# Last chunk of the final down projection finished, normalised and stored in two column halves

A Trainium2 kernel in raw Bass, reviewed for correctness before it was run.

## The reference

~~~python
import jax, jax.numpy as jnp
from jax import lax
import numpy as np
D_MODEL = 1024
BATCH = 1
SEQ = 512
DEPTH = 2
N_MIXERS = 2
SSD_EXPAND = 2
D_INNER = SSD_EXPAND * D_MODEL
HEAD_DIM = 64
N_SSD_HEADS = D_INNER // HEAD_DIM
N_SSD_GROUPS = 4
HEADS_PER_GROUP = N_SSD_HEADS // N_SSD_GROUPS
D_STATE = 128
SSD_CONV = 4
CHUNK = 128
D_XBC = D_INNER + 2 * N_SSD_GROUPS * D_STATE
D_IN_PROJ = D_INNER + D_XBC + N_SSD_HEADS
DT_MIN = 1e-3
DT_MAX = 1e-1
A_MIN = 1.0
A_MAX = 16.0
POOL_WINDOWS = (2, 4, 8, 16)
N_POOL_GROUPS = len(POOL_WINDOWS)
POOL_GROUP_DIM = D_MODEL // N_POOL_GROUPS
D_FF = 2816
FFN_CONV = 3
EPS = 1e-6
kernel_name = 'hybrid_ssd_pool_convffn_trunk'
def rms_norm(x, w):
    xf = x.astype(jnp.float32)
    xf = xf * lax.rsqrt(jnp.mean(xf * xf, axis=-1, keepdims=True) + EPS)
    return (xf * w.astype(jnp.float32)).astype(x.dtype)
def causal_depthwise_conv(x, w, b):
    k = w.shape[0]
    y = lax.conv_general_dilated(x, w[:, None, :].astype(x.dtype), window_strides=(1,),
                                 padding=[(k - 1, 0)],
                                 dimension_numbers=('NWC', 'WIO', 'NWC'),
                                 feature_group_count=x.shape[-1])
    return y + b.astype(x.dtype)
def segsum_decay(a_cum):
    q = a_cum.shape[-1]
    mask = jnp.tril(jnp.ones((q, q), dtype=bool))
    diff = a_cum[..., :, None] - a_cum[..., None, :]
    return jnp.exp(jnp.where(mask, diff, -jnp.inf))
def ssd_chunked(xh, dt, a, bm, cm):
    b, l, h, p = xh.shape
    g, n = bm.shape[2], bm.shape[3]
    r = h // g
    nc = l // CHUNK
    xf = xh.astype(jnp.float32).reshape(b, nc, CHUNK, g, r, p)
    dtc = dt.reshape(b, nc, CHUNK, g, r)
    bc = bm.astype(jnp.float32).reshape(b, nc, CHUNK, g, n)
    cc = cm.astype(jnp.float32).reshape(b, nc, CHUNK, g, n)
    a_dt = jnp.moveaxis(dtc * a.reshape(g, r), 2, -1)
    a_cum = jnp.cumsum(a_dt, axis=-1)
    xdt = xf * dtc[..., None]
    decay = segsum_decay(a_cum)
    cb = jnp.einsum('bclgn,bcsgn->bcgls', cc, bc)
    y_diag = jnp.einsum('bcgls,bcgrls,bcsgrp->bclgrp', cb, decay, xdt)
    decay_to_end = jnp.exp(a_cum[..., -1:] - a_cum)
    states = jnp.einsum('bcsgn,bcgrs,bcsgrp->bcgrpn', bc, decay_to_end, xdt)
    chunk_decay = jnp.exp(a_cum[..., -1])
    def step(carry, inp):
        st, dec = inp
        return carry * dec[..., None, None] + st, carry
    h0 = jnp.zeros((b, g, r, p, n), jnp.float32)
    _, prev = lax.scan(step, h0, (jnp.moveaxis(states, 1, 0), jnp.moveaxis(chunk_decay, 1, 0)))
    prev = jnp.moveaxis(prev, 0, 1)
    y_off = jnp.einsum('bclgn,bcgrpn,bcgrl->bclgrp', cc, prev, jnp.exp(a_cum))
    return (y_diag + y_off).reshape(b, l, h, p)
def ssd_mixer(u, w_in, conv_w, conv_b, dt_bias, a_log, d_skip, norm_w, w_out):
    b, l, _ = u.shape
    zxbcdt = u @ w_in.astype(u.dtype)
    z, xbc, dt = jnp.split(zxbcdt, [D_INNER, D_INNER + D_XBC], axis=-1)
    xbc = jax.nn.silu(causal_depthwise_conv(xbc, conv_w, conv_b))
    xs, bm, cm = jnp.split(xbc, [D_INNER, D_INNER + N_SSD_GROUPS * D_STATE], axis=-1)
    xh = xs.reshape(b, l, N_SSD_HEADS, HEAD_DIM)
    bm = bm.reshape(b, l, N_SSD_GROUPS, D_STATE)
    cm = cm.reshape(b, l, N_SSD_GROUPS, D_STATE)
    dt = jax.nn.softplus(dt.astype(jnp.float32) + dt_bias.astype(jnp.float32))
    a = -jnp.exp(a_log.astype(jnp.float32))
    y = ssd_chunked(xh, dt, a, bm, cm)
    y = y + d_skip.astype(jnp.float32)[:, None] * xh.astype(jnp.float32)
    y = y.reshape(b, l, D_INNER) * jax.nn.silu(z.astype(jnp.float32))
    yg = y.reshape(b, l, N_SSD_GROUPS, D_INNER // N_SSD_GROUPS)
    yg = yg * lax.rsqrt(jnp.mean(yg * yg, axis=-1, keepdims=True) + EPS)
    y = (yg.reshape(b, l, D_INNER) * norm_w.astype(jnp.float32)).astype(u.dtype)
    return y @ w_out.astype(u.dtype)
def pool_mixer(u, w_pool, scale):
    b, l, d = u.shape
    uf = u.astype(jnp.float32)
    cs = jnp.pad(jnp.cumsum(uf, axis=1), ((0, 0), (1, 0), (0, 0)))
    pos = jnp.arange(1, l + 1, dtype=jnp.float32)[None, :, None]
    groups = []
    for k, w in enumerate(POOL_WINDOWS):
        cg = cs[..., k * POOL_GROUP_DIM:(k + 1) * POOL_GROUP_DIM]
        lagged = jnp.pad(cg, ((0, 0), (w - 1, 0), (0, 0)))[:, :l]
        mean = (cg[:, 1:] - lagged) / jnp.minimum(pos, float(w))
        groups.append(mean - uf[..., k * POOL_GROUP_DIM:(k + 1) * POOL_GROUP_DIM])
    mixed = jnp.stack(groups, axis=2)
    out = jnp.einsum('blgc,gcd->blgd', mixed, w_pool.astype(jnp.float32)).reshape(b, l, d)
    return (out * scale.astype(jnp.float32)).astype(u.dtype)
def conv_ffn(u, w_up, conv_w, conv_b, w_down):
    h = u @ w_up.astype(u.dtype)
    h = causal_depthwise_conv(h, conv_w, conv_b)
    gate, val = jnp.split(h, 2, axis=-1)
    return (jax.nn.silu(gate) * val) @ w_down.astype(u.dtype)
def setup_inputs(seed: int = 0) -> dict:
    key = jax.random.key(seed)
    ks = jax.random.split(key, 24)
    n_ssd = (DEPTH + N_MIXERS - 1) // N_MIXERS
    n_pool = DEPTH // N_MIXERS
    nrm = jax.random.normal
    x = nrm(ks[0], (BATCH, SEQ, D_MODEL), jnp.float32)
    ssd_w_in = nrm(ks[1], (n_ssd, D_MODEL, D_IN_PROJ), jnp.float32) * D_MODEL ** -0.5
    ssd_conv_w = nrm(ks[2], (n_ssd, SSD_CONV, D_XBC), jnp.float32) * SSD_CONV ** -0.5
    ssd_conv_b = nrm(ks[3], (n_ssd, D_XBC), jnp.float32) * 0.01
    u = jax.random.uniform(ks[4], (n_ssd, N_SSD_HEADS), jnp.float32)
    dt0 = jnp.exp(u * (np.log(DT_MAX) - np.log(DT_MIN)) + np.log(DT_MIN))
    ssd_dt_bias = dt0 + jnp.log(-jnp.expm1(-dt0))
    ssd_a_log = jnp.log(jax.random.uniform(ks[5], (n_ssd, N_SSD_HEADS), jnp.float32, A_MIN, A_MAX))
    ssd_d = 1.0 + 0.1 * nrm(ks[6], (n_ssd, N_SSD_HEADS), jnp.float32)
    ssd_norm_w = 1.0 + 0.1 * nrm(ks[7], (n_ssd, D_INNER), jnp.float32)
    ssd_w_out = nrm(ks[8], (n_ssd, D_INNER, D_MODEL), jnp.float32) * D_INNER ** -0.5
    pool_w = nrm(ks[9], (n_pool, N_POOL_GROUPS, POOL_GROUP_DIM, POOL_GROUP_DIM), jnp.float32) * POOL_GROUP_DIM ** -0.5
    pool_scale = 1.0 + 0.1 * nrm(ks[10], (n_pool, D_MODEL), jnp.float32)
    ffn_w_up = nrm(ks[11], (DEPTH, D_MODEL, 2 * D_FF), jnp.float32) * D_MODEL ** -0.5
    ffn_conv_w = nrm(ks[12], (DEPTH, FFN_CONV, 2 * D_FF), jnp.float32) * FFN_CONV ** -0.5
    ffn_conv_b = nrm(ks[13], (DEPTH, 2 * D_FF), jnp.float32) * 0.01
    ffn_w_down = nrm(ks[14], (DEPTH, D_FF, D_MODEL), jnp.float32) * D_FF ** -0.5
    norm_mix_pre = 1.0 + 0.1 * nrm(ks[15], (DEPTH, D_MODEL), jnp.float32)
    norm_mix_post = 1.0 + 0.1 * nrm(ks[16], (DEPTH, D_MODEL), jnp.float32)
    norm_ffn_pre = 1.0 + 0.1 * nrm(ks[17], (DEPTH, D_MODEL), jnp.float32)
    norm_ffn_post = 1.0 + 0.1 * nrm(ks[18], (DEPTH, D_MODEL), jnp.float32)
    return {'x': x, 'ssd_w_in': ssd_w_in, 'ssd_conv_w': ssd_conv_w, 'ssd_conv_b': ssd_conv_b,
            'ssd_dt_bias': ssd_dt_bias, 'ssd_a_log': ssd_a_log, 'ssd_d': ssd_d,
            'ssd_norm_w': ssd_norm_w, 'ssd_w_out': ssd_w_out, 'pool_w': pool_w,
            'pool_scale': pool_scale, 'ffn_w_up': ffn_w_up, 'ffn_conv_w': ffn_conv_w,
            'ffn_conv_b': ffn_conv_b, 'ffn_w_down': ffn_w_down, 'norm_mix_pre': norm_mix_pre,
            'norm_mix_post': norm_mix_post, 'norm_ffn_pre': norm_ffn_pre,
            'norm_ffn_post': norm_ffn_post}
def reference(x, ssd_w_in, ssd_conv_w, ssd_conv_b, ssd_dt_bias, ssd_a_log, ssd_d,
              ssd_norm_w, ssd_w_out, pool_w, pool_scale, ffn_w_up, ffn_conv_w, ffn_conv_b,
              ffn_w_down, norm_mix_pre, norm_mix_post, norm_ffn_pre, norm_ffn_post):
    for i in range(DEPTH):
        j = i // N_MIXERS
        h = rms_norm(x, norm_mix_pre[i])
        if i % N_MIXERS == 0:
            mix = ssd_mixer(h, ssd_w_in[j], ssd_conv_w[j], ssd_conv_b[j], ssd_dt_bias[j],
                            ssd_a_log[j], ssd_d[j], ssd_norm_w[j], ssd_w_out[j])
        else:
            mix = pool_mixer(h, pool_w[j], pool_scale[j])
        x = x + rms_norm(mix, norm_mix_post[i])
        f = conv_ffn(rms_norm(x, norm_ffn_pre[i]), ffn_w_up[i], ffn_conv_w[i], ffn_conv_b[i],
                     ffn_w_down[i])
        x = x + rms_norm(f, norm_ffn_post[i])
    return x
_drawn_inputs = setup_inputs
def setup_inputs(seed=0):
    import zlib
    import numpy as np
    out = dict(_drawn_inputs(seed))
    spreads = {}
    factors = {'ssd_conv_b': 4.5, 'ffn_conv_b': 5.133}
    for name, (base, spread) in spreads.items():
        noise = np.random.default_rng([zlib.crc32(name.encode()), seed]).standard_normal(out[name].shape)
        drawn = base * np.exp(spread * noise) if base else spread * noise
        out[name] = __import__('jax').numpy.asarray(drawn.astype(out[name].dtype))
    for name, factor in factors.items():
        out[name] = (out[name] * factor).astype(out[name].dtype)
    return out
~~~

## The kernel before

This version passed the check below.

Parts that the change does not touch are left out, as marked.

~~~python
from contextlib import ExitStack
import concourse.bass as bass
from concourse import mybir
F32 = mybir.dt.float32
F32R = mybir.dt.float32r
ALU = mybir.AluOpType
ACT = mybir.ActivationFunctionType
P = 128
EPS = 1e-6
POOL_WINDOWS = (2, 4, 8, 16)
EDGE = 16
def hybrid_trunk(nc, x, ssd_w_in, ssd_conv_w, ssd_conv_b, ssd_dt_bias, ssd_a_log, ssd_d, ssd_norm_w,
                 ssd_w_out, pool_w, pool_scale, ffn_w_up, ffn_conv_w, ffn_conv_b, ffn_w_down,
                 norm_mix_pre, norm_mix_post, norm_ffn_pre, norm_ffn_post, out):
    T, D = x.shape[1:]
    DB = D // P
    NCH = T // P
    HALF = T // 2
    D_INNER = ssd_w_out.shape[1]
    IB = D_INNER // P
    HEADS = ssd_a_log.shape[1]
    G = 4
    HPG = HEADS // G
    HD = D_INNER // HEADS
    D_XBC = ssd_conv_w.shape[2]
    CB = D_XBC // P
    SSD_TAPS = ssd_conv_w.shape[1]
    D_FF = ffn_w_down.shape[1]
    FB = D_FF // P
    FFN_TAPS = ffn_conv_w.shape[1]
    QPG = IB // G
    OFF = [(0, 1), (0, 2), (0, 3), (1, 2), (1, 3), (2, 3)]
    assert (T, DB, NCH, IB, HPG, HD, CB, FB) == (512, 8, 4, 16, 8, 64, 24, 22)
    SLAB = 2 * D
    BC_SLABS = (CB - IB) // 2
    X_SLABS = IB // 2
    Z_SLABS = IB // 2
    OUT_SLABS = IB // 2
    UP_SLABS = FB
    DOWN_SLABS = FB // 2
    S_BC = 0
    S_X = S_BC + BC_SLABS
    S_Z = S_X + 1
    S_OUT = S_X + X_SLABS + Z_SLABS
    S_UP = [S_OUT + OUT_SLABS, 0]
    S_DOWN = [S_UP[0] + UP_SLABS, 0]
    S_POOL = S_DOWN[0] + DOWN_SLABS
# ... lines 48 to 57 left out
    ROWS = {}
# ... lines 59 to 63 left out
    PAR_ROWS = at
    PAR_TILES = (PAR_ROWS + P - 1) // P
# ... lines 66 to 79 left out
    with ExitStack() as ctx:
        def sb(name, shape, dt=F32, scope=ctx):
            return scope.enter_context(nc.sbuf_tensor(name, shape, dt))
        def sem(name):
            return ctx.enter_context(nc.semaphore(name))
        bank = ctx.enter_context(nc.psum_tensor("bank", [P, 8, T], F32))
# ... lines 86 to 105 left out
        KB = 256
# ... lines 107 to 110 left out
        with ExitStack() as scope:
# ... lines 112 to 120 left out
            SM = [P, NCH, HEADS]
# ... lines 122 to 150 left out
            wdt_raw = sb("wdt_raw", [P, DB, HEADS], scope=scope)
            wdt_hi = sb("wdt_hi", [P, DB, HEADS], F32R, scope=scope)
            wdt_lo = sb("wdt_lo", [P, DB, HEADS], F32R, scope=scope)
        ac_dram = nc.dram_tensor("ac_dram", (HEADS, T), F32, kind="Internal").ap()
        slab_in = [sem("slab_in0"), sem("slab_in1")]
        hi_ready, lo_ready = sem("hi_ready"), sem("lo_ready")
        pool_scaled = sem("pool_scaled")
        blk_done, dt_mm, z_done = sem("blk_done"), sem("dt_mm"), sem("z_done")
        rows_used, f_done = sem("rows_used"), sem("f_done")
        consts, consts_step, win_ready = sem("consts"), sem("consts_step"), sem("win_ready")
        params_in, heads_loaded = sem("params_in"), sem("heads_loaded")
        par_T, par_ready = sem("par_T"), sem("par_ready")
        x_in = [sem(f"x_in{c}") for c in range(NCH)]
        pre_in, post_in, second_in = sem("pre_in"), sem("post_in"), sem("second_in")
        f_sq, f_rms, f_rr, t_ready, x_new = sem("f_sq"), sem("f_rms"), sem("f_rr"), sem("t_ready"), sem("x_new")
        x_sq, x_rms, x_rr, xn_ready = sem("x_sq"), sem("x_rms"), sem("x_rr"), sem("xn_ready")
        tr_done, h_hi_ready, h_ready = sem("tr_done"), sem("h_hi_ready"), sem("h_ready")
        out_stored = sem("out_stored")
        wdt_in, wdt_hi_ready, wdt_ready = sem("wdt_in"), sem("wdt_hi_ready"), sem("wdt_ready")
        dt_feat_ready, dt_T = sem("dt_feat_ready"), sem("dt_T")
        dt_vec, dt_act, cum_ready, end_ready = sem("dt_vec"), sem("dt_act"), sem("cum_ready"), sem("end_ready")
        ac_rows_mm, ac_rows_ready, ac_stored = sem("ac_rows_mm"), sem("ac_rows_ready"), sem("ac_stored")
        rows_in, fs_in = [sem("rows_in0"), sem("rows_in1")], [sem("fs_in0"), sem("fs_in1")]
        conv_tap, conv_part, conv_done, conv_silu = sem("conv_tap"), sem("conv_part"), sem("conv_done"), sem("conv_silu")
        cb_mm, diag_ready, off_ready = sem("cb_mm"), sem("diag_ready"), sem("off_ready")
        x_tok_mm, xdt_ready, xde_ready = sem("x_tok_mm"), sem("xdt_ready"), sem("xde_ready")
        diff_ready, relu_ready, exp_ready, m_ready = sem("diff_ready"), sem("relu_ready"), sem("exp_ready"), sem("m_ready")
        fs_ready, yo_mm, yd_mm, gate_ready = sem("fs_ready"), sem("yo_mm"), sem("yd_mm"), sem("gate_ready")
        y_step, y_done = sem("y_step"), sem("y_done")
        ysq_ready, ysq_added, sum_mm = sem("ysq_ready"), sem("ysq_added"), sem("sum_mm")
        grms_ready, grr_ready, spread_mm, gs_ready = sem("grms_ready"), sem("grr_ready"), sem("spread_mm"), sem("gs_ready")
        yn_ready, y_hi_ready, y_ready = sem("yn_ready"), sem("y_hi_ready"), sem("y_ready")
        gate_silu, u_ready, act_hi_ready, act_ready = sem("gate_silu"), sem("u_ready"), sem("act_hi_ready"), sem("act_ready")
        PRIMED = {
            "vector": [u_ready, act_ready],
        }
        def prime(eng, name):
# ... lines 188 to 192 left out
        def by_cols(tile):
            return tile[:].rearrange("p (k n) -> p k n", n=2 * P)
        def by_rows(tile):
            return tile[:].rearrange("p (k n) -> p k n", n=D)
        def by_group(tile):
            return tile[:].rearrange("p (g k n) -> p g k n", g=G, k=2)
        def chunked(ap, n=P):
            return ap.rearrange("p (c l) -> p c l", l=n)
        def cs(c):
            return slice(c * P, (c + 1) * P)
        ASIDE = {S_UP[0]: 0, S_UP[0] + 1: 1, S_POOL: 0, S_UP[1]: 1}
        def w_parts(n, i=0):
            if isinstance(i, int) and n + 2 * i in ASIDE:
                return wf_hi[ASIDE[n + 2 * i]], wf_lo[ASIDE[n + 2 * i]]
            return w_hi[n % 2], w_lo[n % 2]
        def load(sp, n, source, view, i=0):
            if n >= 2:
                sp.wait_ge(lo_ready, n - 1 + 2 * i)
            sp.dma_start(view(raw[n % 2]), source).then_inc(slab_in[n % 2], 16)
        def split_hi(act, n, i=0, freed=None):
            act.wait_ge(slab_in[n % 2], 16 * (n // 2 + 1) + 16 * i)
            if freed is not None:
                act.wait_ge(*freed)
            act.activation(w_parts(n, i)[0][:], raw[n % 2][:], ACT.Copy).then_inc(hi_ready, 1)
        def split_lo(dve, n, i=0):
            dve.wait_ge(hi_ready, n + 1 + 2 * i)
            hi, lo = w_parts(n, i)
            dve.tensor_tensor(lo[:], raw[n % 2][:], hi[:].bitcast(F32), ALU.subtract).then_inc(lo_ready, 1)
        def three_passes(pe, dst, wh, wl, xh, xl, first, last, **kw):
            pe.matmul(dst, wh, xh, start=first, stop=False, **kw)
            pe.matmul(dst, wh, xl, start=False, stop=False, **kw)
            return pe.matmul(dst, wl, xh, start=False, stop=last, **kw)
        def block_product(pe, dst, slot, j):
            wh, wl, c = by_cols(w_hi[slot]), by_cols(w_lo[slot]), slice(j * P, (j + 1) * P)
            for k in range(DB):
                mm = three_passes(pe, dst, wh[:, k, c], wl[:, k, c], h_hi[:, k, :], h_lo[:, k, :],
                                  k == 0, k == DB - 1)
            return mm
        def f_view(c):
            return bank[:, 2 * c:2 * c + 2, :].rearrange("p b n -> p (b n)")
        def f_stats_act(act, u, c):
            at = 4 * u + c + 1
            act.wait_ge(f_done, at)
            act.activation(stage[:, c, :], f_view(c), ACT.Square, accum_out=ss_f[:, u, c:c + 1]).then_inc(f_sq, 1)
            act.wait_ge(f_sq, at)
            act.activation(rms_f[:, u, c:c + 1], ss_f[:, u, c:c + 1], ACT.Sqrt, bias=eps[:, 0:1],
                           scale=1.0 / D).then_inc(f_rms, 1)
        def renew_dve(dve, u, c, post, post_ready):
            post_norm_dve(dve, u, c, post, post_ready)
            residual_dve(dve, u, c)
        def post_norm_dve(dve, u, c, post, post_ready):
            at = 4 * u + c + 1
            dve.wait_ge(f_rms, at)
            dve.reciprocal(rr_f[:, u, c:c + 1], rms_f[:, u, c:c + 1]).then_inc(f_rr, 1)
            if c == 0:
                dve.wait_ge(*post_ready)
            dve.wait_ge(f_rr, at)
            dve.scalar_tensor_tensor(stage[:, c, :], f_view(c), rr_f[:, u, c:c + 1], post[:, :], ALU.mult,
                                     ALU.mult).then_inc(t_ready, 1)
        def residual_dve(dve, u, c):
            dve.wait_ge(t_ready, 4 * u + c + 1)
            dve.tensor_tensor(xres[:, c, :], xres[:, c, :], stage[:, c, :], ALU.add).then_inc(x_new, 1)
        def root_table_act(act):
            act.activation(eps[:, 1:2], eps[:, 0:1], ACT.Sqrt)
        def x_stats_act(act, v, c):
            at = 4 * v + c + 1
            if v == 0:
                act.wait_ge(x_in[c], 16)
            else:
                act.wait_ge(x_new, 4 * (v - 1) + c + 1)
            act.activation(stage[:, c, :], xres[:, c, :], ACT.Square, accum_out=ss_x[:, v, c:c + 1]).then_inc(x_sq, 1)
            act.wait_ge(x_sq, at)
            act.activation(rms_x[:, v, c:c + 1], ss_x[:, v, c:c + 1], ACT.Sqrt, bias=eps[:, 0:1],
                           scale=1.0 / D).then_inc(x_rms, 1)
        def scale_dve(dve, v, c, pre, pre_ready):
            at = 4 * v + c + 1
            dve.wait_ge(x_rms, at)
            dve.reciprocal(rr_x[:, v, c:c + 1], rms_x[:, v, c:c + 1]).then_inc(x_rr, 1)
            if c == 0:
                dve.wait_ge(*pre_ready)
            dve.wait_ge(x_rr, at)
            dve.scalar_tensor_tensor(stage[:, c, :], xres[:, c, :], rr_x[:, v, c:c + 1], pre[:, :], ALU.mult,
                                     ALU.mult).then_inc(xn_ready, 1)
        def transposes_pe(pe, v, c):
            pe.wait_ge(xn_ready, 4 * v + c + 1)
# ... lines 278 to 288 left out
        def features_dve(dve, v, c):
            for j in range(2):
                dve.wait_ge(h_hi_ready, 8 * v + 2 * c + j + 1)
                dve.tensor_tensor(h_lo[:, 4 * j:4 * j + 4, cs(c)], chunked(bank[:, 2 * c + j, :]),
                                  h_hi[:, 4 * j:4 * j + 4, cs(c)].bitcast(F32), ALU.subtract).then_inc(h_ready, 1)
        def first_blocks_pe(pe, v, slabs, between):
            for half in range(2):
                ts = slice(half * HALF, (half + 1) * HALF)
# ... lines 297 to 311 left out
        def last_tap(act, slot, source, w, b):
            act.activation(tmp[:, slot, :], bank[:, source, :], ACT.Identity, bias=b, scale=w).then_inc(conv_tap, 1)
        def other_taps(dve, count, part, slot, source, weights):
            dve.wait_ge(conv_tap, count + 1)
            n = len(weights)
            for j, w in enumerate(weights):
# ... lines 318 to 320 left out
                dve.scalar_tensor_tensor(tmp[:, slot, back:], bank[:, source, 0:T - back], w,
                                         tmp[:, slot, back:], ALU.mult, ALU.add
                                         ).then_inc(conv_part if j < n - 1 else conv_done, 1)
        X0 = CB - IB
        BC_BANK = [0, 1, 2, 3, 4, 5, 6, 1]
# ... lines 326 to 337 left out
        def tap_act(act, n):
# ... lines 339 to 341 left out
            if n >= 4:
                act.wait_ge(conv_silu, n - 3 if n < X0 + 2 else n - 1)
            last_tap(act, conv_slot(n), conv_bank(n), col("conv_w", (SSD_TAPS - 1) * CB + xbc_of(n)),
                     col("conv_b", xbc_of(n)))
        def silu_act(act, n):
            act.wait_ge(conv_done, n + 1)
            act.activation(xbc[:, xbc_of(n), :], tmp[:, conv_slot(n), :], ACT.Silu).then_inc(conv_silu, 1)
        def taps_dve(dve, n):
            other_taps(dve, n, 2 * n, conv_slot(n), conv_bank(n),
# ... lines 351 to 353 left out
        DT_STEPS = 16
# ... lines 355 to 357 left out
        def dt_chain_act(act):
# ... lines 359 to 362 left out
            act.wait_ge(dt_act, 2)
            act.activation(e_dt[:], e_dt[:], ACT.Exp, scale=-1.0).then_inc(dt_act, 1)
            act.wait_ge(dt_vec, 2)
            act.activation(l_dt[:], u_dt[:], ACT.Ln).then_inc(dt_act, 1)
# ... lines 367 to 409 left out
        def end_factors_dve(dve):
            dve.wait_ge(dt_act, 7)
            dve.tensor_tensor(end_dt[:, 0:4:3, :], to_end[:, 0:2, :], dt[:, 0:2, :], ALU.mult).then_inc(end_ready, 1)
            dve.tensor_tensor(end_dt[:, 5, :], to_end[:, 2, :], dt[:, 2, :], ALU.mult).then_inc(end_ready, 1)
            dve.wait_ge(end_ready, 1)
            dve.tensor_tensor(end_dt[:, 1:5:3, :], end_dt[:, 0:4:3, :], chunk_decay[:, 1:3, :],
                              ALU.mult).then_inc(end_ready, 1)
            dve.wait_ge(end_ready, 3)
            dve.tensor_tensor(end_dt[:, 2, :], end_dt[:, 1, :], chunk_decay[:, 2, :], ALU.mult).then_inc(end_ready, 1)
        def dt_split_act(act):
            act.wait_ge(wdt_in, 16)
# ... lines 421 to 435 left out
        def dt_sums_pe(pe):
# ... lines 437 to 442 left out
            pe.matmul(bank[:, 2, 0:NCH * HEADS], upper[:], rhs, start=True, stop=True)
            pe.matmul(bank[:, 3, 0:NCH * HEADS], ones[:], rhs, start=True, stop=True).then_inc(cum_ready, 1)
        X_BANK, Z_BANK, TOK_BANK, YO_BANK, YD_BANK = 1, 4, 5, 6, 7
        CB_BANK = [0, 2, 3, 3]
        CB_AT = [0, 0, 0, 2 * P]
        SPREAD_BANK = [0, 0, 0, 3]
# ... lines 449 to 485 left out
        def diag_dve(dve, g):
            dve.wait_ge(cb_mm, g + 1)
            diag = chunked(cb_diag[g % 2][:, :])
            dve.tensor_tensor(diag[:, 0, :], bank[:, 0, 0:P], upper[:], ALU.mult).then_inc(diag_ready, 1)
            dve.tensor_tensor(diag[:, 1, :], bank[:, 2, 0:P], upper[:], ALU.mult).then_inc(diag_ready, 1)
            dve.tensor_tensor(diag[:, 2:4, :], chunked(bank[:, 3, :])[:, 0:3:2, :],
# ... lines 492 to 584 left out
        def decay_act(act, p):
            relu_act(act, p)
            act.wait_ge(relu_ready, p + 1)
            act.activation(decay[:, p % 2, :, :], decay[:, p % 2, :, :], ACT.Exp, scale=-1.0).then_inc(exp_ready, 1)
            act.wait_ge(fs_in[p % 2], 32 * (p // 2 + 1))
            act.activation(from_start[:, p % 2, P:], from_start[:, p % 2, P:], ACT.Exp).then_inc(fs_ready, 1)
# ... lines 591 to 595 left out
        def square_act(act, p):
            act.wait_ge(y_done, p + 1)
            if p % QPG == 0:
                if p:
                    act.wait_ge(sum_mm, p // QPG)
                act.activation(sq_sum[:, :], xbc[:, p, :], ACT.Square).then_inc(ysq_ready, 1)
            else:
                if p > 1:
                    act.wait_ge(ysq_added, squares_added(p))
                act.activation(sq[:, :], xbc[:, p, :], ACT.Square).then_inc(ysq_ready, 1)
        def add_squares_pool(pool, p):
            pool.wait_ge(ysq_ready, p + 1)
            if squares_added(p):
                pool.wait_ge(ysq_added, squares_added(p))
            pool.tensor_tensor(sq_sum[:, :], sq_sum[:, :], sq[:, :], ALU.add).then_inc(ysq_added, 1)
        def rms_act(act, g):
            act.wait_ge(sum_mm, g + 1)
            if g < G - 1:
                act.wait_ge(y_step, 3 * QPG * (g + 1) + 1)
            act.activation(group_ms[:, g, :], bank[:, sum_bank(g), 0:NCH], ACT.Sqrt, bias=eps[:, 0:1],
                           scale=1.0 / (D_INNER // G)).then_inc(grms_ready, 1)
        def group_scale_act(act, g):
            act.wait_ge(spread_mm, g + 1)
# ... lines 619 to 660 left out
        def mask_dve(dve, p):
# ... lines 662 to 664 left out
            dve.tensor_tensor(decay[:, p % 2, :, :], decay[:, p % 2, :, :],
                              cb_diag[g % 2][:, :].unsqueeze(1).to_broadcast([P, 2, T]), ALU.mult).then_inc(m_ready, 1)
        def x_dt_dve(dve, p):
            heads = slice(2 * p, 2 * p + 2)
# ... lines 669 to 672 left out
            dve.tensor_tensor(xdt[:, :].rearrange("p (c h d) -> p c h d", h=2, d=HD), tok,
                              dt[:, :, heads].unsqueeze(3).to_broadcast([P, NCH, 2, HD]),
                              ALU.mult).then_inc(xdt_ready, 1)
            if p:
                dve.wait_ge(yo_mm, p)
            else:
                dve.wait_ge(end_ready, 4)
            for c, i, n in ((0, 0, 3), (1, 3, 2), (2, 5, 1)):
                dve.tensor_tensor(xde[:, i:i + n, :].rearrange("p c (h d) -> p c h d", d=HD),
                                  tok[:, c:c + 1].to_broadcast([P, n, 2, HD]),
                                  end_dt[:, i:i + n, heads].unsqueeze(3).to_broadcast([P, n, 2, HD]),
                                  ALU.mult).then_inc(xde_ready, 1)
        def y_off_dve(dve, p):
            dve.wait_ge(fs_ready, p + 1)
            dve.wait_ge(yo_mm, p + 1)
            dve.tensor_tensor(tmp[:, 3, P:], bank[:, YO_BANK, P:], from_start[:, p % 2, P:],
                              ALU.mult).then_inc(y_step, 1)
        def y_dve(dve, p):
            dve.wait_ge(yd_mm, p + 1)
            dve.scalar_tensor_tensor(tmp[:, 2, :], xbc[:, p, :], d_pair[:, p:p + 1], bank[:, YD_BANK, :],
                                     ALU.mult, ALU.add).then_inc(y_step, 1)
            dve.wait_ge(y_step, 3 * p + 2)
            dve.tensor_tensor(tmp[:, 2, P:], tmp[:, 2, P:], tmp[:, 3, P:], ALU.add).then_inc(y_step, 1)
            dve.wait_ge(y_step, 3 * p + 3)
            dve.wait_ge(gate_ready, p + 1)
            dve.tensor_tensor(xbc[:, p, :], tmp[:, 2, :], gate[:, :], ALU.mult).then_inc(y_done, 1)
        def grr_dve(dve, g):
            dve.wait_ge(grms_ready, g + 1)
            dve.reciprocal(group_ms[:, g, :], group_ms[:, g, :]).then_inc(grr_ready, 1)
        def norm_dve(dve, p):
            dve.wait_ge(gs_ready, p // QPG + 1)
            dve.wait_ge(ysq_ready, p + 1)
            dve.scalar_tensor_tensor(xbc[:, p, :], xbc[:, p, :], col("ssd_norm", p), group_scale[:, :], ALU.mult,
                                     ALU.mult).then_inc(yn_ready, 1)
        def y_lo_dve(dve, s):
            dve.wait_ge(y_hi_ready, s + 1)
            dve.tensor_tensor(y_lo[s % 2][:, :, :], xbc[:, 2 * s:2 * s + 2, :], y_hi[s % 2][:, :, :].bitcast(F32),
                              ALU.subtract).then_inc(y_ready, 1)
        def scan_dve(dve, k):
# ... lines 712 to 734 left out
            if k == IB - 2:
                y_lo_dve(dve, 1)
        def rows_chunk(pe, n, xs, c, first=False, last=False, between=None):
            wh, wl = (by_rows(t) for t in w_parts(n))
            for k, (xh, xl) in enumerate(xs):
                for x, w, start, stop in ((xh, wh, first and k == 0, False), (xh, wl, False, False),
                                          (xl, wh, False, last and k == 1)):
                    for j in range(2):
                        mm = pe.matmul(bank[:, 2 * c + j, :], x[:, cs(c)], w[:, k, j * T:(j + 1) * T],
                                       start=start, stop=stop)
                if between is not None and k == 0:
                    between()
            return mm
        def first_rows(pe, n, xs, banks_read):
            for c in range(NCH):
                if c == 2:
                    pe.wait_ge(*banks_read)
                mm = rows_chunk(pe, n, xs, c, first=True)
            mm.then_inc(rows_used, 1)
        def next_rows(pe, n, xs):
            for c in range(NCH):
                mm = rows_chunk(pe, n, xs, c)
            mm.then_inc(rows_used, 1)
        def last_rows(pe, n, xs, ready, chunk0=None, chunk1=None):
            rows_chunk(pe, n, xs[0], 0)
            rows_chunk(pe, n, xs[0], 1)
            pe.wait_ge(lo_ready, n + 2)
            pe.wait_ge(*ready)
            for c in range(2):
                rows_chunk(pe, n + 1, xs[1], c, last=True).then_inc(f_done, 1)
            rows_chunk(pe, n, xs[0], 2)
            rows_chunk(pe, n + 1, xs[1], 2, last=True).then_inc(f_done, 1)
            if chunk0 is not None:
                chunk0()
            rows_chunk(pe, n, xs[0], 3)
            rows_chunk(pe, n + 1, xs[1], 3, last=True, between=chunk1).then_inc(f_done, 1)
        def out_xs(s):
            return [(y_hi[s % 2][:, k, :], y_lo[s % 2][:, k, :]) for k in range(2)]
        def out_chunk(pe, s, c):
            return rows_chunk(pe, S_OUT + s, out_xs(s), c, first=s == 0)
        def out_open_pe(pe):
            pe.wait_ge(y_step, 3 * IB - 1)
            out_chunk(pe, 0, 3)
            sums_pe(pe, G - 1)
            pe.wait_ge(gate_ready, IB)
            out_chunk(pe, 0, 2)
            spread_pe(pe, G - 1)
            out_chunk(pe, 1, 3)
            pe.wait_ge(gs_ready, G)
            out_chunk(pe, 0, 1).then_inc(rows_used, 1)
            out_chunk(pe, 1, 2)
            out_chunk(pe, 1, 1).then_inc(rows_used, 1)
        def out_pe(pe):
            for s in range(2, OUT_SLABS - 1):
                pe.wait_ge(lo_ready, S_OUT + s + 1)
                pe.wait_ge(y_ready, s + 1)
                if s < OUT_SLABS - 2:
                    next_rows(pe, S_OUT + s, out_xs(s))
                else:
                    last_rows(pe, S_OUT + s, [out_xs(s), out_xs(s + 1)], (y_ready, OUT_SLABS),
                              lambda: transposes_pe(pe, 1, 0), lambda: transposes_pe(pe, 1, 1))
        def down_xs(s):
            return [(act_hi[:, 2 * s + k, :], act_lo[:, 2 * s + k, :]) for k in range(2)]
        def down_pe(pe, l, chunk0=None, chunk1=None):
            for s in range(DOWN_SLABS - 1):
                n = S_DOWN[l] + s
                pe.wait_ge(lo_ready, n + 1)
                pe.wait_ge(act_ready, 1 + FB * l + 2 * s + 2)
                if s == 0:
                    first_rows(pe, n, down_xs(0), (conv_done, CONV0[l] + 2 * FB))
                elif s < DOWN_SLABS - 2:
                    next_rows(pe, n, down_xs(s))
                else:
                    last_rows(pe, n, [down_xs(s), down_xs(s + 1)], (act_ready, 1 + FB * l + FB), chunk0, chunk1)
        CONV0 = [CB, CB + 2 * FB]
        PART0 = [2 * CB, 2 * CB + 2 * FB]
        def up_bank(i, q):
            return q if isinstance(i, int) and i == 0 else 4 + q
        def up_pe(pe, l, i):
            for s in range(2):
                pe.wait_ge(lo_ready, S_UP[l] + s + 1 + 2 * i)
                for j in range(2):
                    q = 2 * s + j
                    if not isinstance(i, int) or i > 1:
                        pe.wait_ge(conv_done, CONV0[l] + q - 3 + 4 * i)
                    block_product(pe, bank[:, 4 + q, :], (S_UP[l] + s) % 2, j).then_inc(blk_done, 1)
        def up_act(act, l, i):
            for s in range(2):
                if not (isinstance(i, int) and i == 0):
                    freed = (blk_done, CB + 2 * FB * l + 2 * s + 4 * i)
                    if l == 0 and isinstance(i, int) and 2 * i + s + 1 < 4:
                        freed = (f_done, 4)
                    split_hi(act, S_UP[l] + s + 1, i, freed)
                for j in range(2):
                    q, blk = 2 * s + j, s * FB + j
                    act.wait_ge(blk_done, CB + 2 * FB * l + q + 1 + 4 * i)
                    if s == 0:
                        act.wait_ge(u_ready, 1 + FB * l + 2 * i)
                    else:
                        act.wait_ge(act_ready, 1 + FB * l + 2 * i)
                    last_tap(act, q, up_bank(i, q), col("ffn_w", (l * FFN_TAPS + FFN_TAPS - 1) * 2 * FB + blk + 2 * i),
                             col("ffn_b", l * 2 * FB + blk + 2 * i))
                if s == 0:
                    for j in range(2):
                        act.wait_ge(conv_done, CONV0[l] + j + 1 + 4 * i)
                        act.activation(tmp[:, j, :], tmp[:, j, :], ACT.Silu).then_inc(gate_silu, 1)
            for j in range(2):
                act.wait_ge(u_ready, 1 + FB * l + j + 1 + 2 * i)
                act.activation(act_hi[:, bass.ds(2 * i + j, 1), :].rearrange("p a l -> p (a l)"),
                               tmp[:, 2 + j, :], ACT.Copy).then_inc(act_hi_ready, 1)
        def up_dve(dve, l, i):
            for s in range(2):
# ... lines 847 to 853 left out
            for j in range(2):
                dve.wait_ge(gate_silu, FB * l + j + 1 + 2 * i)
                dve.wait_ge(conv_done, CONV0[l] + 2 + j + 1 + 4 * i)
                dve.tensor_tensor(tmp[:, 2 + j, :], tmp[:, j, :], tmp[:, 2 + j, :], ALU.mult).then_inc(u_ready, 1)
            for j in range(2):
                blk = bass.ds(2 * i + j, 1)
                dve.wait_ge(act_hi_ready, FB * l + j + 1 + 2 * i)
                dve.tensor_tensor(act_lo[:, blk, :].rearrange("p a l -> p (a l)"), tmp[:, 2 + j, :],
                                  act_hi[:, blk, :].rearrange("p a l -> p (a l)").bitcast(F32),
                                  ALU.subtract).then_inc(act_ready, 1)
        def down_freed(l, s):
            return (blk_done, CB + 2 * FB * l + 2 * FB) if s == 1 else (rows_used, 6 + 9 * l + s - 1)
# ... lines 866 to 884 left out
        def pool_group_pe(pe, c):
# ... lines 886 to 889 left out
            for w in range(G):
                dst = bank[:, 2 * c + w // 2, (w % 2) * HALF:(w % 2 + 1) * HALF]
                for k in range(2):
# ... lines 893 to 895 left out
                    mm = pe.matmul(dst, xl, wh[:, w, k, :], start=False, stop=k == 1)
            mm.then_inc(f_done, 1)
        def pool_weights_dve(dve):
            dve.wait_ge(slab_in[S_POOL % 2], 16 * (S_POOL // 2 + 1))
            dve.wait_ge(second_in, 48)
            w = by_group(raw[S_POOL % 2])
            scale = pool_scale_b[:, :].rearrange("p (g n) -> p g n", g=G).unsqueeze(2).to_broadcast([P, G, 2, HALF])
            dve.tensor_tensor(w, w, scale, ALU.mult).then_inc(pool_scaled, 1)
        def row_of(src, l):
            return src[l:l + 1, :].to_broadcast([P, D])
        block = ctx.enter_context(nc.Block())
        @block.sync
        def _(sp):
            def load_x(c):
                sp.dma_start(xres[:, c, :], x_chunks[c]).then_inc(x_in[c], 16)
            load_x(0)
            sp.dma_start(pre_b[:, :], row_of(norm_mix_pre, 0)).then_inc(pre_in, 16)
# ... lines 913 to 918 left out
            for j, src in enumerate((ssd_dt_bias, ssd_a_log, ssd_d)):
                sp.dma_start(heads_in[:, j, :], src[0:1, :].to_broadcast([P, HEADS])).then_inc(heads_loaded, 16)
            sp.dma_start(post_b[:, :], row_of(norm_mix_post, 0)).then_inc(post_in, 16)
            for s in range(2, BC_SLABS):
                load(sp, s, w_in_slabs[Z_SLABS + X_SLABS + s], by_cols)
# ... lines 924 to 951 left out
            for l in range(2):
# ... lines 953 to 956 left out
                if l == 0:
                    sp.wait_ge(t_ready, 4)
                    sp.dma_start(post_b[:, :], row_of(norm_ffn_post, 0)).then_inc(post_in, 16)
                    sp.wait_ge(xn_ready, 8)
                    sp.dma_start(pre_b[:, :], row_of(norm_mix_pre, 1)).then_inc(pre_in, 16)
                else:
                    sp.wait_ge(t_ready, 8)
                    sp.dma_start(post_b[:, :], row_of(norm_ffn_post, 1)).then_inc(post_in, 16)
                with sp.Fori(3, UP_SLABS // 2) as i:
                    for s in range(2):
                        up_slab(s, i)
                for s in range(DOWN_SLABS):
                    load(sp, S_DOWN[l] + s, w_down_slabs[l][s], by_rows)
                if l == 0:
                    sp.wait_ge(rows_used, 6 + 8)
                    for tile, src, row in ((pool_scale_b, pool_scale, 0), (post2_b, norm_mix_post, 1),
                                           (pre2_b, norm_ffn_pre, 1)):
                        sp.dma_start(tile[:, :], row_of(src, row)).then_inc(second_in, 16)
                    load(sp, S_POOL, w_pool_slab, by_group)
            for c in range(NCH):
                sp.wait_ge(x_new, 12 + c + 1)
                sp.dma_start(out_chunks[c], xres[:, c, :]).then_inc(out_stored, 16)
            sp.wait_ge(out_stored, 16 * NCH)
        @block.gpsimd
        def _(pool):
            n = [0]
            def step(ins):
                n[0] += 1
                ins.then_inc(consts_step, 1)
                pool.wait_ge(consts_step, n[0])
            pool.memset(par_rows[:, PAR_TILES - 1, :], 0.0).then_inc(consts, 1)
            pool.memset(eps[:], EPS).then_inc(consts, 1)
            step(pool.memset(ident[:], 0.0))
            pool.affine_select(out=ident[:], in_=ident[:], compare_op=ALU.not_equal, fill=1.0, base=0,
                               pattern=[[-1, P]], channel_multiplier=1).then_inc(consts, 1)
            step(pool.memset(ones[:], 1.0))
            pool.affine_select(out=upper[:], in_=ones[:], compare_op=ALU.is_ge, fill=0.0, base=0,
                               pattern=[[1, P]], channel_multiplier=-1).then_inc(consts, 1)
            pool.wait_ge(consts, 4)
            for g, w in enumerate(POOL_WINDOWS):
                step(pool.memset(win_main[:, g, :], 1.0 / w))
# ... lines 998 to 1061 left out
        def _(act):
# ... lines 1063 to 1152 left out
            split_hi(act, S_UP[1] + 1, 0, (f_done, 8))
            features_act(act, 2, 3)
            x_stats_act(act, 3, 1)
            features_act(act, 3, 0)
            features_act(act, 3, 1)
            f_stats_act(act, 2, 2)
            x_stats_act(act, 3, 2)
            f_stats_act(act, 2, 3)
            features_act(act, 3, 2)
            x_stats_act(act, 3, 3)
            split_hi(act, S_UP[1] + 2, 0)
            features_act(act, 3, 3)
            up_act(act, 1, 0)
            up_act(act, 1, 1)
            with act.Fori(2, UP_SLABS // 2) as i:
                up_act(act, 1, i)
            for s in range(1, DOWN_SLABS):
                split_hi(act, S_DOWN[1] + s, 0, down_freed(1, s))
            for c in range(NCH):
                f_stats_act(act, 3, c)
        @block.vector
        def _(dve):
            prime(dve, "vector")
            mix_pre0, ffn_pre0, mix_pre1, ffn_pre1 = (pre_in, 16), (pre_in, 32), (pre_in, 48), (second_in, 48)
            mix_post0, ffn_post0, ffn_post1 = (post_in, 16), (post_in, 32), (post_in, 48)
            scale_dve(dve, 0, 0, pre_b, mix_pre0)
            scale_dve(dve, 0, 1, pre_b, mix_pre0)
            features_dve(dve, 0, 0)
            split_lo(dve, 0)
            features_dve(dve, 0, 1)
            scale_dve(dve, 0, 2, pre_b, mix_pre0)
            split_lo(dve, 1)
            dve.wait_ge(par_T, 1)
            dve.tensor_copy(par[:, :], bank[:, 7, :]).then_inc(par_ready, 1)
            scale_dve(dve, 0, 3, pre_b, mix_pre0)
            features_dve(dve, 0, 2)
            features_dve(dve, 0, 3)
            dt_split_dve(dve)
            taps_dve(dve, 0)
# ... lines 1192 to 1261 left out
            features_dve(dve, 2, 3)
            scale_dve(dve, 3, 1, pre2_b, ffn_pre1)
            features_dve(dve, 3, 0)
            features_dve(dve, 3, 1)
            renew_dve(dve, 2, 2, post2_b, ffn_pre1)
            split_lo(dve, S_UP[1] + 1)
            scale_dve(dve, 3, 2, pre2_b, ffn_pre1)
            renew_dve(dve, 2, 3, post2_b, ffn_pre1)
            features_dve(dve, 3, 2)
            scale_dve(dve, 3, 3, pre2_b, ffn_pre1)
            features_dve(dve, 3, 3)
            split_lo(dve, S_UP[1] + 2)
            up_dve(dve, 1, 0)
            up_dve(dve, 1, 1)
            with dve.Fori(2, UP_SLABS // 2) as i:
                up_dve(dve, 1, i)
            for s in range(1, DOWN_SLABS):
                split_lo(dve, S_DOWN[1] + s)
            for c in range(NCH):
                renew_dve(dve, 3, c, post_b, ffn_post1)
_OUTPUT = (1, 512, 1024)
_INPUTS = ["x", "ssd_w_in", "ssd_conv_w", "ssd_conv_b", "ssd_dt_bias", "ssd_a_log", "ssd_d", "ssd_norm_w",
           "ssd_w_out", "pool_w", "pool_scale", "ffn_w_up", "ffn_conv_w", "ffn_conv_b", "ffn_w_down",
           "norm_mix_pre", "norm_mix_post", "norm_ffn_pre", "norm_ffn_post"]
def kernel(**inputs):
    import numpy as np
    import concourse.bacc as bacc
    from concourse.bass_utils import run_bass_kernel_spmd
    nc = bacc.Bacc("TRN2", target_bir_lowering=False, num_devices=1)
    arrays, args = {}, []
    for name in _INPUTS:
        a = np.ascontiguousarray(inputs[name])
        arrays[f"in_{name}"] = a
        args.append(nc.dram_tensor(f"in_{name}", a.shape, mybir.dt.from_np(a.dtype), kind="ExternalInput").ap())
    args.append(nc.dram_tensor("result", _OUTPUT, F32, kind="ExternalOutput").ap())
    hybrid_trunk(nc, *args)
    return run_bass_kernel_spmd(nc, [arrays], core_ids=[0]).results[0]["result"]
~~~

## The change

The change shortens the kernel's tail. For the last 128 tokens of the second FFN, the tensor engine finishes the first 512 output columns before the other 512. The scalar engine sums squares half by half, joining the two sums through the bias of the square root. The vector engine applies the post-norm weight to each half before the RMS is known, then does scale and residual in one instruction per half, and each half is stored as soon as it is ready.

~~~diff
--- before.py
+++ after.py
@@ -165,8 +165,10 @@
         f_sq, f_rms, f_rr, t_ready, x_new = sem("f_sq"), sem("f_rms"), sem("f_rr"), sem("t_ready"), sem("x_new")
         x_sq, x_rms, x_rr, xn_ready = sem("x_sq"), sem("x_rms"), sem("x_rr"), sem("xn_ready")
         tr_done, h_hi_ready, h_ready = sem("tr_done"), sem("h_hi_ready"), sem("h_ready")
         out_stored = sem("out_stored")
+        half_done, half_sq, half_part, half_scaled, half_out = (sem("half_done"), sem("half_sq"), sem("half_part"),
+                                                                sem("half_scaled"), sem("half_out"))
         wdt_in, wdt_hi_ready, wdt_ready = sem("wdt_in"), sem("wdt_hi_ready"), sem("wdt_ready")
         dt_feat_ready, dt_T = sem("dt_feat_ready"), sem("dt_T")
         dt_vec, dt_act, cum_ready, end_ready = sem("dt_vec"), sem("dt_act"), sem("cum_ready"), sem("end_ready")
         ac_rows_mm, ac_rows_ready, ac_stored = sem("ac_rows_mm"), sem("ac_rows_ready"), sem("ac_stored")
@@ -236,8 +238,38 @@
             act.activation(stage[:, c, :], f_view(c), ACT.Square, accum_out=ss_f[:, u, c:c + 1]).then_inc(f_sq, 1)
             act.wait_ge(f_sq, at)
             act.activation(rms_f[:, u, c:c + 1], ss_f[:, u, c:c + 1], ACT.Sqrt, bias=eps[:, 0:1],
                            scale=1.0 / D).then_inc(f_rms, 1)
+        LAST = NCH - 1
+        HALVES = [slice(0, T), slice(T, 2 * T)]
+        def last_stats_act(act):
+            at = 4 * 4
+            act.wait_ge(half_done, 1)
+            act.activation(stage[:, LAST, HALVES[0]], bank[:, 2 * LAST, :], ACT.Square,
+                           accum_out=ss_f[:, 3, LAST:LAST + 1]).then_inc(half_sq, 1)
+            act.wait_ge(half_sq, 1)
+            act.activation(rms_x[:, 0, 0:1], ss_f[:, 3, LAST:LAST + 1], ACT.Identity, bias=eps[:, 0:1],
+                           scale=1.0 / D).then_inc(half_part, 1)
+            act.wait_ge(f_done, at)
+            act.activation(stage[:, LAST, HALVES[1]], bank[:, 2 * LAST + 1, :], ACT.Square,
+                           accum_out=ss_x[:, 0, 0:1]).then_inc(half_sq, 1)
+            act.wait_ge(half_sq, 2)
+            act.wait_ge(half_part, 1)
+            act.activation(rms_f[:, 3, LAST:LAST + 1], ss_x[:, 0, 0:1], ACT.Sqrt, bias=rms_x[:, 0, 0:1],
+                           scale=1.0 / D).then_inc(f_rms, 1)
+        def last_renew_dve(dve, post):
+            dve.wait_ge(half_done, 1)
+            dve.tensor_tensor(tmp[:, 0, :], bank[:, 2 * LAST, :], post[:, HALVES[0]], ALU.mult).then_inc(half_scaled, 1)
+            dve.wait_ge(f_done, 4 * 4)
+            dve.tensor_tensor(tmp[:, 1, :], bank[:, 2 * LAST + 1, :], post[:, HALVES[1]],
+                              ALU.mult).then_inc(half_scaled, 1)
+            dve.wait_ge(f_rms, 4 * 4)
+            dve.reciprocal(rr_f[:, 3, LAST:LAST + 1], rms_f[:, 3, LAST:LAST + 1]).then_inc(f_rr, 1)
+            dve.wait_ge(f_rr, 4 * 4)
+            for h in range(2):
+                dve.wait_ge(half_scaled, h + 1)
+                dve.scalar_tensor_tensor(xres[:, LAST, HALVES[h]], tmp[:, h, :], rr_f[:, 3, LAST:LAST + 1],
+                                         xres[:, LAST, HALVES[h]], ALU.mult, ALU.add).then_inc(half_out, 1)
         def renew_dve(dve, u, c, post, post_ready):
             post_norm_dve(dve, u, c, post, post_ready)
             residual_dve(dve, u, c)
         def post_norm_dve(dve, u, c, post, post_ready):
@@ -754,9 +786,18 @@
         def next_rows(pe, n, xs):
             for c in range(NCH):
                 mm = rows_chunk(pe, n, xs, c)
             mm.then_inc(rows_used, 1)
-        def last_rows(pe, n, xs, ready, chunk0=None, chunk1=None):
+        def rows_by_half(pe, n, xs, c):
+            wh, wl = (by_rows(t) for t in w_parts(n))
+            for j in range(2):
+                ts = HALVES[j]
+                for k, (xh, xl) in enumerate(xs):
+                    pe.matmul(bank[:, 2 * c + j, :], xh[:, cs(c)], wh[:, k, ts], start=False, stop=False)
+                    pe.matmul(bank[:, 2 * c + j, :], xh[:, cs(c)], wl[:, k, ts], start=False, stop=False)
+                    mm = pe.matmul(bank[:, 2 * c + j, :], xl[:, cs(c)], wh[:, k, ts], start=False, stop=k == 1)
+                mm.then_inc(half_done if j == 0 else f_done, 1)
+        def last_rows(pe, n, xs, ready, chunk0=None, chunk1=None, halved=False):
             rows_chunk(pe, n, xs[0], 0)
             rows_chunk(pe, n, xs[0], 1)
             pe.wait_ge(lo_ready, n + 2)
             pe.wait_ge(*ready)
@@ -766,9 +807,12 @@
             rows_chunk(pe, n + 1, xs[1], 2, last=True).then_inc(f_done, 1)
             if chunk0 is not None:
                 chunk0()
             rows_chunk(pe, n, xs[0], 3)
-            rows_chunk(pe, n + 1, xs[1], 3, last=True, between=chunk1).then_inc(f_done, 1)
+            if halved:
+                rows_by_half(pe, n + 1, xs[1], 3)
+            else:
+                rows_chunk(pe, n + 1, xs[1], 3, last=True, between=chunk1).then_inc(f_done, 1)
         def out_xs(s):
             return [(y_hi[s % 2][:, k, :], y_lo[s % 2][:, k, :]) for k in range(2)]
         def out_chunk(pe, s, c):
             return rows_chunk(pe, S_OUT + s, out_xs(s), c, first=s == 0)
@@ -804,9 +848,10 @@
                     first_rows(pe, n, down_xs(0), (conv_done, CONV0[l] + 2 * FB))
                 elif s < DOWN_SLABS - 2:
                     next_rows(pe, n, down_xs(s))
                 else:
-                    last_rows(pe, n, [down_xs(s), down_xs(s + 1)], (act_ready, 1 + FB * l + FB), chunk0, chunk1)
+                    last_rows(pe, n, [down_xs(s), down_xs(s + 1)], (act_ready, 1 + FB * l + FB), chunk0, chunk1,
+                              l == 1)
         CONV0 = [CB, CB + 2 * FB]
         PART0 = [2 * CB, 2 * CB + 2 * FB]
         def up_bank(i, q):
             return q if isinstance(i, int) and i == 0 else 4 + q
@@ -972,12 +1017,15 @@
                     for tile, src, row in ((pool_scale_b, pool_scale, 0), (post2_b, norm_mix_post, 1),
                                            (pre2_b, norm_ffn_pre, 1)):
                         sp.dma_start(tile[:, :], row_of(src, row)).then_inc(second_in, 16)
                     load(sp, S_POOL, w_pool_slab, by_group)
-            for c in range(NCH):
+            for c in range(LAST):
                 sp.wait_ge(x_new, 12 + c + 1)
                 sp.dma_start(out_chunks[c], xres[:, c, :]).then_inc(out_stored, 16)
-            sp.wait_ge(out_stored, 16 * NCH)
+            for h in range(2):
+                sp.wait_ge(half_out, h + 1)
+                sp.dma_start(out_chunks[LAST][:, HALVES[h]], xres[:, LAST, HALVES[h]]).then_inc(out_stored, 16)
+            sp.wait_ge(out_stored, 16 * (LAST + 2))
         @block.gpsimd
         def _(pool):
             n = [0]
             def step(ins):
@@ -1167,10 +1215,11 @@
             with act.Fori(2, UP_SLABS // 2) as i:
                 up_act(act, 1, i)
             for s in range(1, DOWN_SLABS):
                 split_hi(act, S_DOWN[1] + s, 0, down_freed(1, s))
-            for c in range(NCH):
+            for c in range(LAST):
                 f_stats_act(act, 3, c)
+            last_stats_act(act)
         @block.vector
         def _(dve):
             prime(dve, "vector")
             mix_pre0, ffn_pre0, mix_pre1, ffn_pre1 = (pre_in, 16), (pre_in, 32), (pre_in, 48), (second_in, 48)
@@ -1276,10 +1325,11 @@
             with dve.Fori(2, UP_SLABS // 2) as i:
                 up_dve(dve, 1, i)
             for s in range(1, DOWN_SLABS):
                 split_lo(dve, S_DOWN[1] + s)
-            for c in range(NCH):
+            for c in range(LAST):
                 renew_dve(dve, 3, c, post_b, ffn_post1)
+            last_renew_dve(dve, post_b)
 _OUTPUT = (1, 512, 1024)
 _INPUTS = ["x", "ssd_w_in", "ssd_conv_w", "ssd_conv_b", "ssd_dt_bias", "ssd_a_log", "ssd_d", "ssd_norm_w",
            "ssd_w_out", "pool_w", "pool_scale", "ffn_w_up", "ffn_conv_w", "ffn_conv_b", "ffn_w_down",
            "norm_mix_pre", "norm_mix_post", "norm_ffn_pre", "norm_ffn_post"]
~~~

## The check

The check is the build for the chip, then a run in the instruction-level simulator with its race detector on. The run must end, and the outputs must be finite and agree with the reference within bounds. The ways it can end:

A. it passes
B. a data race: two accesses to the same memory (SBUF, PSUM or DRAM) that nothing orders, a PSUM bank conflict among them
C. a semaphore race: a wait that different increments can meet, or an increment or clear that is not ordered with a wait and can change what the wait sees
D. deadlock or hang: instructions wait on each other for ever, whether the build finds the cycle, the simulator stops, or the run times out
E. NaN or inf turns up in an output or on the way
F. wrong values: finite, but they differ from the reference by more than the check allows
G. a read of memory that was never written or still holds another tile's data, or an access out of bounds
H. the build refuses the kernel: no space, an operand or instruction that the hardware rules do not allow, or a check of the builder such as low-precision accumulation
I. the chip stops the program with an error

## The review, before the run

**PSUM banks 6 and 7, scalar engine against vector engine.** This is the riskiest place. In `last_stats_act` the scalar engine runs `act.wait_ge(half_done, 1)` and squares `bank[:, 2 * LAST, :]`, which is bank 6. In `last_renew_dve` the vector engine runs `dve.wait_ge(half_done, 1)` and multiplies the same `bank[:, 2 * LAST, :]` by `post`. Both wait on the same matmul increment and neither waits on the other.

Bank 7 repeats this: both engines wait for `f_done` 16 and then read `bank[:, 2 * LAST + 1, :]`. The two semaphores that could order the pairs, `half_sq` and `half_scaled`, are each waited on only by the engine that raises them.

Both accesses are reads, so the bytes are safe. The bank is not. The Trainium skill (PSUM — Partial Sum Buffer) says that ScalarE and VectorE may not be in one bank and quadrant together, reads against reads included, and that colliding reads return wrong data.

Overlap is likely in time. By the time bank 7 is complete, both engines have had six matmuls of time in which to finish with bank 6. Both then start 512-column reads on the same increment.

The earlier code respected the rule. `post_norm_dve` waits for `f_rms`, raised after the Square. `other_taps` waits for `conv_tap`, and `features_dve` for `h_hi_ready`. `rms_act` waits for a `y_step` count that falls just after the next group's first `y_off_dve`, which looks like keeping two reads of one bank apart, though `sum_bank` is not shown.

**Tensor engine against readers.** `rows_by_half` finishes bank 6, raises `half_done`, then writes bank 7. No reader touches bank 7 before `f_done` 16. Safe.

**Accumulation.** `rows_chunk(pe, n, xs[0], 3)` precedes it, every new matmul has `start=False`, and the products are xh·wh, xh·wl, xl·wh for both k. The column slices equal `j*T:(j+1)*T`. Safe.

**Counts.**
- `f_done`: chunks 0 to 2 give 13 to 15, and half 1 gives 16.
- `f_rms` and `f_rr`: 15 after chunk 2, then one more each, so 16.
- `half_sq`, `half_scaled` and `half_out` reach 2; `half_done` and `half_part` reach 1.
- `x_new` is needed up to 15 only.
- `out_stored`: 3·16 + 2·16 = 80 = `16 * (LAST + 2)`.

No wait is out of reach, and each new semaphore has one producer engine raising it in order. The scalar engine's tail waits only on the tensor engine and itself, so no cycle forms.

**Reused SBUF.**
- `tmp[:, 0]` and `tmp[:, 1]` were last read by the vector engine's gate multiply. Its `u_ready` is waited on by the scalar engine, whose `act_hi_ready` the vector engine waited on. Safe.
- `stage[:, LAST, :]` was last read by the tensor engine, before `half_done` in its program order. Safe.
- `rms_x[:, 0, 0:1]` and `ss_x[:, 0, 0:1]` belong to the first norm, whose readers finished long before. The accumulator output must overwrite old contents for `ss_x` to be right; the new code takes that meaning, but the shown lines do not prove it.
- `xres[:, LAST, ...]` is updated in place by one engine, and each half's store waits for `half_out`.

**Post weights.** `renew_dve(dve, 3, 0, ...)` already waited for `post_in` 48, and `post` is 2·512 wide. Safe.

**Numerics.** `rms_x` takes ss0/D + EPS, then Sqrt takes ss1/D plus that bias. This is the same mean square, EPS counted once. (f·post)·rr + x differs only in rounding.

**Build.** Each vector instruction has at most one PSUM input, bias operands are `[P, 1]`, and five more semaphores still fit.

Least trust: the unordered `bank` reads of `last_stats_act` and `last_renew_dve`. What remains open is whether the detector reports two readers of one bank.

A 0.26, B 0.66, C 0.01, D 0.01, E 0.01, F 0.02, G 0.01, H 0.01, I 0.01

Forecast: B

## The result

The version failed with a data race.

~~~text
PsumBankConflict: PSUM bank conflict (core 0): Activation READ(bank) and the earlier DVE READ(bank) both use PSUM bank 6, partitions 0-31, and nothing orders them: the earlier instruction is DVE instruction #764 and engine Activation is only synchronized with DVE instructions through #754. Two engines may not access one 2048-byte PSUM bank within the same 32-partition quadrant at the same time, reads included and whether or not their bytes overlap (here partitions 0-127 on DVE and 0-127 on Activation): the bank is one single-ported RAM per partition and the hardware does not arbitrate. On trn2 the NEFF runs to completion and NRT reports TRAINIUM_NC_ERROR_TYPE_PSUM_COLLISION (NRT_EXEC_COMPLETED_WITH_ERR, code 1004), a colliding read can return corrupted data and a colliding Activation or DVE write is mostly dropped; measured for every pairing of a PE write, an Activation read or write and a DVE read or write in one block, clean across quadrants and across banks. Order the two with a semaphore wait, or put them on different banks. (neuron-cc's scheduler fences such pairs, in a pass concourse does not run; Tile serializes the accesses to each PSUM bank.)
Prior Instruction I-7267 : DVE TensorTensor wait:S[half_done]>=1 out=[dt.float32@tmp_set:[[2048, 128], [1, 512]]] in=[dt.float32@bank_set+3072:[[4096, 128], [1, 512]], dt.float32@post_b_set:[[1024, 128], [1, 512]]] op=AluOpType.mult  update:S[half_scaled]++1
Current Instruction I-5913 : ACT Activation wait:S[half_done]>=1 out=[dt.float32@stage_set+3072:[[4096, 128], [1, 512]], dt.float32@ss_f_set+15:[[16, 128], [1, 1]]] in=[dt.float32@bank_set+3072:[[4096, 128], [1, 512]], 0, 1, 0] func=ActivationFunctionType.Square  update:S[half_sq]++1
~~~

## The repair

A later version passed the same check. Against the failing version:

~~~diff
--- before.py
+++ after.py
@@ -251,21 +251,21 @@
                            scale=1.0 / D).then_inc(half_part, 1)
             act.wait_ge(f_done, at)
             act.activation(stage[:, LAST, HALVES[1]], bank[:, 2 * LAST + 1, :], ACT.Square,
                            accum_out=ss_x[:, 0, 0:1]).then_inc(half_sq, 1)
             act.wait_ge(half_sq, 2)
             act.wait_ge(half_part, 1)
             act.activation(rms_f[:, 3, LAST:LAST + 1], ss_x[:, 0, 0:1], ACT.Sqrt, bias=rms_x[:, 0, 0:1],
                            scale=1.0 / D).then_inc(f_rms, 1)
         def last_renew_dve(dve, post):
-            dve.wait_ge(half_done, 1)
+            dve.wait_ge(half_sq, 1)
             dve.tensor_tensor(tmp[:, 0, :], bank[:, 2 * LAST, :], post[:, HALVES[0]], ALU.mult).then_inc(half_scaled, 1)
-            dve.wait_ge(f_done, 4 * 4)
+            dve.wait_ge(half_sq, 2)
             dve.tensor_tensor(tmp[:, 1, :], bank[:, 2 * LAST + 1, :], post[:, HALVES[1]],
                               ALU.mult).then_inc(half_scaled, 1)
             dve.wait_ge(f_rms, 4 * 4)
             dve.reciprocal(rr_f[:, 3, LAST:LAST + 1], rms_f[:, 3, LAST:LAST + 1]).then_inc(f_rr, 1)
             dve.wait_ge(f_rr, 4 * 4)
             for h in range(2):
                 dve.wait_ge(half_scaled, h + 1)
                 dve.scalar_tensor_tensor(xres[:, LAST, HALVES[h]], tmp[:, h, :], rr_f[:, 3, LAST:LAST + 1],
                                          xres[:, LAST, HALVES[h]], ALU.mult, ALU.add).then_inc(half_out, 1)
~~~

## Why

The fault is two wait lines that give the scalar engine and the vector engine the same starting signal for the same PSUM bank, with nothing between the two engines.

In `last_stats_act` the scalar engine runs `act.wait_ge(half_done, 1)` and then the Square of `bank[:, 2 * LAST, :]`. In `last_renew_dve` the vector engine runs `dve.wait_ge(half_done, 1)` and then multiplies `bank[:, 2 * LAST, :]` by `post`. With `LAST` equal to 3 this is bank 6, and 6 · 512 is the `bank_set+3072` in both printed instructions. Both instructions also carry `wait:S[half_done]>=1`.

That wait orders each reader after the tensor engine's last write to the bank. It does not order one reader against the other. The scalar engine raises `half_sq` after its read, but only the scalar engine waits on it. The vector engine raises `half_scaled` after its read, but only the vector engine waits on that.

The tool says that Activation is synchronized with DVE only through #754, while the conflicting read is #764. The code fits this distance if separate waits are not numbered. After its last `split_lo` the vector engine issues three instructions in each of three `renew_dve` calls, which is nine, and the bank 6 multiply is the tenth. The last `split_lo` reaches the scalar engine through the tensor engine: `last_rows` has `pe.wait_ge(lo_ready, n + 2)` before the matmul that raises `half_done`. In its tail the scalar engine waits only on tensor-engine semaphores and its own. That #754 is this `split_lo` is an inference from the count, since the tool does not print it.

The detector follows waits, so its report does not depend on whether the two reads met in simulated time. Reads are included because the rule concerns the bank, and no value needs to be overwritten.

Bank 7 had the same shape. Both engines waited for `f_done` 16 and then read `bank[:, 2 * LAST + 1, :]`. The message names only bank 6. Whether bank 7 alone would have been reported is not run.

The repair changes two lines, and both belong to the fault. `dve.wait_ge(half_sq, 1)` replaces the wait on `half_done`. The scalar engine raises `half_sq` to 1 when its Square of bank 6 completes, so the vector read now follows the scalar read. `dve.wait_ge(half_sq, 2)` does the same for bank 7. The dropped waits are not lost: the Square behind count 1 itself waited for `half_done` 1, and the Square behind count 2 waited for `f_done` 16.

This is a cure, because the two reads of each bank can no longer overlap. It adds no cycle: the scalar engine's tail waits, even through the tensor engine, on nothing that the vector engine issues after its last `split_lo`. The price is that each multiply starts after the Square of its half. The effect on run time is not shown.

The repaired version passed with every other line of the change in place. The split accumulation, the `EPS` carried in the bias, the reuse of `ss_x` and the half stores therefore did not cause the failure.

## On a chip

By the Trainium skill (PSUM — Partial Sum Buffer), harm is possible: a scalar read and a vector read that overlap on one bank and quadrant raise `PSUM_COLLISION`, the run ends with status 1004, and colliding reads mostly return wrong data. That could spoil the sum of squares or the scaled half of the last chunk. No chip run of this kernel is shown, so whether the two reads would meet in a given run is not settled.

## The review in hindsight

The review named the cause and the letter. The deciding step was to follow each semaphore to its waiters: "The two semaphores that could order the pairs, `half_sq` and `half_scaled`, are each waited on only by the engine that raises them." It then did not stop at the bytes being safe for two reads, but applied the bank rule to reads as well.

The comparison with older code also carried weight. `post_norm_dve` reads its banks only after `f_rms`, which follows the Square, so the new code had dropped an order that the old code kept.

It left open whether the detector reports two readers of one bank and kept 0.26 for a pass; the run closes that. Its remark "Overlap is likely in time" was argued from six matmuls of slack without a measured time, and the report did not need it. Its open question on the accumulator output of `ss_x` is eased by the repaired version, which kept that line and passed.

## What to carry to other kernels

When a change lets two engines start from one tensor-engine increment, list every PSUM bank that each of them touches next. Two readers of one bank and quadrant on different engines need an order between them, even though neither writes. A shared wait on the producer gives none; let one reader wait on a semaphore that the other's read instruction itself raises on completion. Look for this above all where work is moved ahead of a wait that used to separate the engines.
